# A change to a kernel

A Trainium2 kernel in Tile for eight cores. Each change is traced through the code before it is run; then its result is given, and at the end why.

## The inputs

From the reference program:

~~~python
D_MODEL = 1024
BATCH = 1
SEQ = 1024
DEPTH = 1
N_META = 16
SSM_WIDTH = 1024
SSM_GROUP = 16
SSM_GROUPS = SSM_WIDTH // SSM_GROUP
SSM_STATE = 64
DT_MIN = 1e-3
DT_MAX = 1e-1
HGRN_WIDTH = 1024
HGRN_HEAD_DIM = 128
HGRN_HEADS = HGRN_WIDTH // HGRN_HEAD_DIM
HGRN_CHUNK = 16
D_FF = 2816
CONV_WIDTH = 3
EPS = 1e-6
IN_COLS = SSM_WIDTH + 4 * HGRN_WIDTH + 2 * D_MODEL
kernel_name = 'hybrid_s5_hgrn2_gated_merge_block'
_drawn_inputs = setup_float32
def setup_float32(seed: int = 0) -> dict:
    key = jax.random.key(0)
    ks = jax.random.split(key, 24)
    f32 = jnp.float32
    def nrm(k, shape, scale):
        return jax.random.normal(k, shape, f32) * scale
    n_idx = jnp.arange(SSM_STATE, dtype=f32)
    return {
        'x': nrm(ks[0], (BATCH, SEQ, D_MODEL), 1.0),
        'meta_tokens': nrm(ks[1], (N_META, D_MODEL), 1.0),
        'mix_norm_g': 1.0 + nrm(ks[2], (DEPTH, D_MODEL), 0.02),
        'w_in': nrm(ks[3], (DEPTH, D_MODEL, IN_COLS), D_MODEL ** -0.5),
        'ssm_lambda_re': -0.5 + nrm(ks[4], (DEPTH, SSM_GROUPS, SSM_STATE), 0.01),
        'ssm_lambda_im': math.pi * n_idx + nrm(ks[5], (DEPTH, SSM_GROUPS, SSM_STATE), 0.01),
        'ssm_log_dt': jax.random.uniform(ks[6], (DEPTH, SSM_GROUPS), f32, math.log(DT_MIN), math.log(DT_MAX)),
        'ssm_b_re': nrm(ks[7], (DEPTH, SSM_GROUPS, SSM_STATE, SSM_GROUP), (2 * SSM_GROUP) ** -0.5),
        'ssm_b_im': nrm(ks[8], (DEPTH, SSM_GROUPS, SSM_STATE, SSM_GROUP), (2 * SSM_GROUP) ** -0.5),
        'ssm_c_re': nrm(ks[9], (DEPTH, SSM_GROUPS, SSM_GROUP, SSM_STATE), SSM_STATE ** -0.5),
        'ssm_c_im': nrm(ks[10], (DEPTH, SSM_GROUPS, SSM_GROUP, SSM_STATE), SSM_STATE ** -0.5),
        'ssm_d': nrm(ks[11], (DEPTH, SSM_WIDTH), 1.0),
        'ssm_w_glu': nrm(ks[12], (DEPTH, SSM_WIDTH, SSM_WIDTH), SSM_WIDTH ** -0.5),
        'w_ssm_proj': nrm(ks[13], (DEPTH, SSM_WIDTH, D_MODEL), SSM_WIDTH ** -0.5),
        'hgrn_lb_logits': nrm(ks[14], (DEPTH + 1, HGRN_WIDTH), 0.1),
        'hgrn_norm_g': 1.0 + nrm(ks[15], (DEPTH, HGRN_HEAD_DIM), 0.02),
        'w_hgrn_proj': nrm(ks[16], (DEPTH, HGRN_WIDTH, D_MODEL), HGRN_WIDTH ** -0.5),
        'w_out': nrm(ks[17], (DEPTH, D_MODEL, D_MODEL), D_MODEL ** -0.5),
        'ffn_norm_g': 1.0 + nrm(ks[18], (DEPTH, D_MODEL), 0.02),
        'w_up': nrm(ks[19], (DEPTH, D_MODEL, 2 * D_FF), D_MODEL ** -0.5),
        'conv_w': nrm(ks[20], (DEPTH, CONV_WIDTH, 2 * D_FF), CONV_WIDTH ** -0.5),
        'conv_b': nrm(ks[21], (DEPTH, 2 * D_FF), 0.01),
        'w_down': nrm(ks[22], (DEPTH, D_FF, D_MODEL), D_FF ** -0.5),
        'final_norm_g': 1.0 + nrm(ks[23], (D_MODEL,), 0.02),
    }
def setup_float32(seed=0):
    import zlib
    import numpy as np
    out = dict(_drawn_inputs(seed))
    spreads = {}
    factors = {'mix_norm_g': 3.572,
     'ssm_lambda_re': 64.0,
     'ssm_lambda_im': 25.256,
     'ssm_log_dt': 25.84,
     'ssm_b_re': 36.152,
     'ssm_b_im': 35.768,
     'ssm_c_re': 35.968,
     'ssm_c_im': 35.872,
     'hgrn_norm_g': 8.0,
     'ffn_norm_g': 12.265,
     'conv_b': 23.195,
     'final_norm_g': 8.447}
    for name, (base, spread) in spreads.items():
        noise = np.random.default_rng([zlib.crc32(name.encode()), seed]).standard_normal(out[name].shape)
        drawn = base * np.exp(spread * noise) if base else spread * noise
        out[name] = __import__('jax').numpy.asarray(drawn.astype(out[name].dtype))
    for name, factor in factors.items():
        out[name] = (out[name] * factor).astype(out[name].dtype)
    return out
def setup_inputs():
    return {k: jnp.asarray(v).astype(jnp.bfloat16) for k, v in setup_float32(0).items()}
~~~

## The kernel

This version passes the check below. Parts that the changes do not touch are left out, as marked.

~~~python
import math
import ml_dtypes
import numpy as np
import concourse.bass as bass
from concourse import mybir
from concourse.kernels.custom_comms import mesh
AF = mybir.ActivationFunctionType
ALU = mybir.AluOpType
F32 = mybir.dt.float32
BF = mybir.dt.bfloat16
MULT, ADD, SUB = ALU.mult, ALU.add, ALU.subtract
CORES = ("core_a", "core_b", "hbm")
NT = 1040
EPS = 1e-6
MAGIC = 12582912.0
TWO_PI = 2.0 * math.pi
GROUPS = [list(range(8))]
CH = [(0, 352), (352, 704), (704, 1040)]
TRIPLES = [(0, 3), (3, 6), (6, 8)]
def input_shard_spec():
    return {
        "ssm_lambda_re": (None, CORES, None),
        "ssm_lambda_im": (None, CORES, None),
        "ssm_log_dt": (None, CORES),
        "ssm_b_re": (None, CORES, None, None),
        "ssm_b_im": (None, CORES, None, None),
        "ssm_c_re": (None, CORES, None, None),
        "ssm_c_im": (None, CORES, None, None),
        "ssm_d": (None, CORES),
        "hgrn_lb_logits": (None, CORES),
    }
def _constants():
    f = np.zeros((128, 144), np.float32)
    f[:, 0:9] = np.arange(9)
# ... lines 35 to 45 left out
def kernel(tc, ins, outs):
    nc = tc.nc
    V, A, G, T, S = nc.vector, nc.scalar, nc.gpsimd, nc.tensor, nc.sync
# ... lines 49 to 52 left out
    cf_d = nc.inline_tensor(cf_np, name="cst_f")
    cb_d = nc.inline_tensor(cb_np, name="cst_b")
    loads = []
    def wload(dst, src):
        d = S.dma_start(out=dst, in_=src)
        if len(loads) >= 2:
            tc.add_manual_dep(
                d.ins,
                loads[-2].ins.name,
                mybir.DependencyInfo(mybir.DependencyClass.Sync, mybir.DependencyReason.DATA),
                reason="limit loads in flight",
            )
        loads.append(d)
        return d
    keep = tc.alloc_tile_pool(name="keep", bufs=1)
    psum = tc.alloc_tile_pool(name="psum", bufs=8, space=bass.MemoryType.PSUM)
    arena = tc.alloc_tile_pool(name="arena", bufs=1)
    W_, X_, A_ = 0, 65536, 113152
    offs_ = {}
    def region(base, items):
        for name, size in items:
            offs_[name] = base
            base += (size + 31) // 32 * 32
        return base
    region(W_, [("wglu", 16384), ("wsp", 16384), ("whp", 16384), ("wout", 16384)])
    region(W_, [("dn1", 8192), ("dn2", 8192), ("dn3", 8192), ("dn4", 8192), ("dn5", 8192), ("dn0", 8192)])
# ... lines 79 to 91 left out
    end_a = region(
        A_,
        [("b0", 4160), ("b1", 4160), ("b2", 4160), ("b3", 4160), ("b4", 4160), ("b5", 4608), ("b6", 4608)]
        + [("va0", 1568), ("vb0", 1568), ("va1", 1568), ("vb1", 1568), ("Wc", 2080), ("Ws", 2080)]
        + [("rstd", 4160), ("sinT", 2080), ("cosT", 2080), ("sel", 4096), ("XT", 4160), ("M12", 4608)]
        + [("Tm", 2048), ("X", 2304), ("BZ", 3840), ("uT", 2080), ("U", 2080)]
        + [("Yg", 2080), ("kk_", 2304), ("yT", 2080), ("smask", 2080)]
        + [("prm", 160), ("mk", 288), ("u9", 288)]
        + [("bR", 256), ("bI", 256), ("crow", 512), ("vrow", 256), ("lr", 128), ("li", 128)]
        + [("ld", 32), ("dsk", 32), ("dt8", 32), ("tau8", 64), ("cwr", 512), ("em", 160), ("rho", 128), ("rst", 64)],
    )
    for alias, name in (
        [("u130", "b0"), ("rt", "b1"), ("rt2", "b2"), ("fs", "b0"), ("fsg", "b1"), ("lf", "b2"), ("cum", "b3")]
        + [("cc", "b4"), ("ma", "b5"), ("mb", "b6"), ("st", "b3"), ("xa", "b3"), ("xb", "b4"), ("oT", "b0"), ("ors", "b1"), ("sc", "X")]
        + [("vt", "BZ"), ("yb", "uT"), ("osq", "U"), ("sendB", "Yg"), ("sq0", "Yg"), ("sq1", "XT")]
    ):
        offs_[alias] = offs_[name]
    region(offs_["b5"], [("qz", 2080), ("kraw", 2080)])
    region(offs_["b6"], [("ogs", 2080)])
    region(offs_["b2"], [("eq", 2080), ("ek", 2080)])
    region(offs_["XT"], [("kt", 2080), ("qt", 2080)])
    region(offs_["sinT"], [(f"sg{i}", 512) for i in range(4)] + [(f"sp{i}", 256) for i in range(6)])
    end_b = region(
        A_,
# ... lines 116 to 119 left out
    class _Arena:
        def __init__(self):
            self.turn = {}
        def tile(self, shape, dtype, name, tag=None, bufs=1):
            key = name
            if bufs > 1:
                n = self.turn.get(name, 0)
                self.turn[name] = n + 1
                key = f"{name}{n % bufs}"
            return arena.tile(shape, dtype, name=f"t_{key}", tag=f"{key}_{len(self.turn)}_{self.uid()}", offset=offs_[key])
        def uid(self):
            self.turn["_"] = self.turn.get("_", 0) + 1
            return self.turn["_"]
    pa = wb = fin = pb = _Arena()
    def ps(dtype=F32):
        if dtype == F32:
            return psum.tile([128, 512], F32, tag="ps", name="ps")
        return psum.tile([128, 1024], BF, tag="ps", name="psb")
    phase = [0, [], []]
    def act(ph, o, i, func, **kw):
        assert ph >= phase[0]
        if ph > phase[0]:
            phase[:] = [ph, [], phase[1]]
        ins_ = A.preload_act_table_set(func) if isinstance(func, str) else A.activation(o, i, func, **kw)
        for before in phase[2]:
            tc.add_manual_dep(
                ins_.ins,
                before,
                mybir.DependencyInfo(mybir.DependencyClass.NoSync, mybir.DependencyReason.DATA),
                reason="function table order",
            )
        if isinstance(func, str):
            phase[2] = phase[2] + [ins_.ins.name]
        phase[1].append(ins_.ins.name)
        return ins_
    cf = keep.tile([128, 144], F32, name="cf")
    cb = keep.tile([128, 416], BF, name="cb")
    lr = pa.tile([8, 64], BF, name="lr")
    li = pa.tile([8, 64], BF, name="li")
    ld = pa.tile([8, 1], BF, name="ld")
    dsk = pa.tile([8, 16], BF, name="dsk")
    bR = pa.tile([128, 8, 16], BF, name="bR")
    bI = pa.tile([128, 8, 16], BF, name="bI")
    crow = pa.tile([128, 2, 2, 64], BF, name="crow")
    vrow = pa.tile([19, 128], BF, name="vrow")
    xT = pa.tile([128, 8, NT], BF, name="xT")
    wA = [pa.tile([128, 8, 128], BF, name=f"wA{i}") for i in range(7)]
    wv = ins["w_in"][0].rearrange("(k p) (i c) -> p k i c", p=128, i=7)
    def load_wa(i):
        S.dma_start(out=wA[i][:], in_=wv[:, :, i, bass.ds(pid * 128, 128)])
    A.dma_start_transpose(xT[:, :, 0:16], ins["meta_tokens"][:, :])
    for lo, hi in ((16, 352), (352, 704), (704, 1040)):
        A.dma_start_transpose(xT[:, :, lo:hi], ins["x"][0, lo - 16 : hi - 16, :])
    S.dma_start(out=ld[:], in_=ins["ssm_log_dt"].rearrange("o g -> g o"))
    S.dma_start(out=li[:], in_=ins["ssm_lambda_im"][0])
    S.dma_start(out=lr[:], in_=ins["ssm_lambda_re"][0])
    S.dma_start(out=vrow[0:8, :], in_=ins["mix_norm_g"].rearrange("o (k p) -> (o k) p", p=128))
    S.dma_start(out=cb[:], in_=cb_d[:, :])
    load_wa(0)
    load_wa(2)
    G.dma_start(out=vrow[8:16, :], in_=ins["ffn_norm_g"].rearrange("o (k p) -> (o k) p", p=128))
    G.dma_start(out=vrow[16:17, :], in_=ins["hgrn_norm_g"][:, :])
    G.dma_start(out=vrow[17:19, :], in_=ins["hgrn_lb_logits"][:, :])
    G.dma_start(out=dsk[:], in_=ins["ssm_d"].rearrange("o (g h) -> (o g) h", h=16))
    S.dma_start(out=cf[:], in_=cf_d[:, :])
    for h in range(2):
        S.dma_start(out=bR[64 * h : 64 * h + 64, :, :], in_=ins["ssm_b_re"][0].rearrange("g n h -> n g h"))
        S.dma_start(out=bI[64 * h : 64 * h + 64, :, :], in_=ins["ssm_b_im"][0].rearrange("g n h -> n g h"))
        G.dma_start(out=crow[:, 0, h, :], in_=ins["ssm_c_re"][0].rearrange("g h n -> (g h) n"))
        G.dma_start(out=crow[:, 1, h, :], in_=ins["ssm_c_im"][0].rearrange("g h n -> (g h) n"))
    for i in (1, 3, 5, 6, 4):
        load_wa(i)
    cwr = pa.tile([128, 2, 128], BF, name="cwr")
    S.dma_start(out=cwr[0:88, 0, :], in_=ins["conv_w"][0, 0:2, :].rearrange("j (m p) -> (j m) p", p=128))
    S.dma_start(out=cwr[0:44, 1, :], in_=ins["conv_w"][0, 2, :].rearrange("(m p) -> m p", p=128))
    S.dma_start(out=cwr[44:88, 1, :], in_=ins["conv_b"][0].rearrange("(m p) -> m p", p=128))
    ident, anti, bmask, esel = cb[:, 0:128], cb[:, 128:256], cb[:, 256:384], cb[:, 384:416]
    wglu = wb.tile([128, 8, 1024], BF, name="wglu")
    wsp = wb.tile([128, 8, 1024], BF, name="wsp")
    whp = wb.tile([128, 8, 1024], BF, name="whp")
    for t_, n_ in ((wglu, "ssm_w_glu"), (wsp, "w_ssm_proj"), (whp, "w_hgrn_proj")):
        v_ = ins[n_][0].rearrange("(k p) c -> p k c", p=128)
        for h in range(2):
# ... lines 203 to 205 left out
    def load_up(pool, j):
        t_ = pool.tile([128, 8, 2, 256], BF, name=f"up{j}")
        for u in range(2):
            wload(t_[:, :, u, :], upv[:, :, u, 256 * j : 256 * j + 256])
        up_t.append(t_)
    ones = keep.tile([128, 128], BF, name="ones")
    G.memset(ones[:], 1.0 / 1024)
    ones_v = keep.tile([128, 128], BF, name="ones_v")
    G.memset(ones_v[:], 1.0 / 128)
    halfpi = keep.tile([128, 1], F32, name="halfpi")
    G.memset(halfpi[:], 1.570796)
    epsb = keep.tile([128, 1], F32, name="epsb")
    G.memset(epsb[:], EPS)
    mhalf = keep.tile([128, 1], F32, name="mhalf")
    G.memset(mhalf[:], -0.5)
    idf = keep.tile([8, 8], F32, name="idf")
    pv = ps(BF)
    T.transpose(pv[:, 0:8], vrow[0:8, :], ident[0:8, 0:8])
    vecs = keep.tile([128, 8], F32, name="vecs")
    V.tensor_copy(vecs[:], pv[:, 0:8])
    sm = pa.tile([8, 19, 64], F32, name="sm")
    def q_(i):
        return sm[:, i, :]
    dt8 = pa.tile([8, 1], F32, name="dt8")
# ... lines 230 to 240 left out
    act(1, q_(6), q_(0), AF.Tanh, scale=0.5)
    act(1, q_(4), q_(3), AF.Sin)
    act(1, q_(5), q_(3), AF.Sin, scale=0.5)
# ... lines 244 to 263 left out
    st = pa.tile([8, 5, 128], F32, name="st")
# ... lines 265 to 270 left out
    )
    V.tensor_copy(idf[:], ident[0:8, 0:8])
    pp = ps()
    for m in range(5):
        T.transpose(pp[:, 8 * m : 8 * m + 8], st[:, m, :], idf[:])
    prm = pa.tile([128, 5, 8], F32, name="prm")
    V.tensor_copy(prm[:], pp[:, 0:40].rearrange("p (m g) -> p m g", g=8))
    xg = pa.tile([128, 8, NT], BF, name="xg")
    rstd = pa.tile([128, NT], F32, name="rstd")
    uT = pa.tile([128, NT], BF, name="uT")
    fsg = pa.tile([128, NT], F32, name="fsg")
    def mm_proj(i, lo, hi):
        p_ = ps()
        for k in range(8):
            T.matmul(p_[:, 0 : hi - lo], lhsT=wA[i][:, k, :], rhs=xg[:, k, lo:hi], start=k == 0, stop=k == 7)
        return p_[:, 0 : hi - lo]
    def x_norm(ci):
        lo, hi = CH[ci]
        n = hi - lo
        sq = pa.tile([128, 8, 352], BF, name=f"sq{ci % 2}")
        A.activation(sq[:, 0:4, 0:n], xT[:, 0:4, lo:hi], AF.Square)
        V.tensor_mul(sq[:, 4:8, 0:n], xT[:, 4:8, lo:hi], xT[:, 4:8, lo:hi])
        p_ = ps()
        for k in range(8):
            T.matmul(p_[:, 0:n], lhsT=ones[:], rhs=sq[:, k, 0:n], start=k == 0, stop=k == 7)
        act(2, rstd[:, lo:hi], p_[:, 0:n], AF.Ln, bias=epsb[:])
        act(2, rstd[:, lo:hi], rstd[:, lo:hi], AF.Exp, scale=-0.5)
        for k in range(8):
            V.scalar_tensor_tensor(
                xg[:, k, lo:hi], xT[:, k, lo:hi], vecs[:, k : k + 1], rstd[:, lo:hi], MULT, MULT
            )
        V.tensor_copy(uT[:, lo:hi], mm_proj(0, lo, hi))
    act(2, None, None, "natural_log_exp_and_others")
    x_norm(0)
    x_norm(1)
    x_norm(2)
    sel = pa.tile([128, 2, 8, 128], BF, name="sel")
    G.memset(sel[:], 0.0)
    G.tensor_copy(
        sel[:].rearrange("p b j (jj h) -> p b (j jj) h", h=16)[:, :, ::9, :],
        esel.rearrange("p (b h) -> p b h", b=2).unsqueeze(2).to_broadcast([128, 2, 8, 16]),
    )
    BZ = pa.tile([128, 8, 15, 16], BF, name="BZ")
    G.memset(BZ[:], 0.0)
    smask = pa.tile([128, NT], BF, name="smask")
    G.memset(smask[:], 1.0)
    G.memset(smask[:, 0:1], 0.0)
    G.memset(smask[:, 16:NT].rearrange("p (c t) -> p c t", t=32)[:, :, 0:1], 0.0)
    pv2 = ps(BF)
    T.transpose(pv2[:, 0:19], vrow[:, :], ident[0:19, 0:19])
    vec2 = keep.tile([128, 19], F32, name="vec2")
    V.tensor_copy(vec2[:], pv2[:, 0:19])
    lbd = keep.tile([128, 4], F32, name="lbd")
    V.tensor_sub(lbd[:, 0:1], vec2[:, 17:18], vec2[:, 18:19])
    ghalf = vec2[:, 16:17]
    pcw = ps(BF)
    for h in range(2):
        T.transpose(pcw[:, 88 * h : 88 * h + 88], cwr[0:88, h, :], ident[0:88, 0:88])
    cw = keep.tile([128, 4, 44], F32, name="cw")
    V.tensor_copy(cw[:].rearrange("p a b -> p (a b)"), pcw[:, 0:176])
    kio, offs, cio = cf[:, 0:9], cf[:, 9:13], cf[:, 13:143]
    u9 = pa.tile([128, 8, 9], F32, name="u9")
    kb = kio.unsqueeze(1).to_broadcast([128, 8, 9])
    V.tensor_tensor(u9[:], prm[:, 1, :].unsqueeze(2).to_broadcast([128, 8, 9]), kb, MULT)
    w4 = pa.tile([128, 4, 72], F32, name="w4")
    r4 = pa.tile([128, 4, 72], F32, name="r4")
    V.tensor_tensor(
        w4[:],
        u9[:].rearrange("p g k -> p (g k)").unsqueeze(1).to_broadcast([128, 4, 72]),
        offs.unsqueeze(2).to_broadcast([128, 4, 72]),
        ADD,
    )
    V.tensor_scalar(r4[:], w4[:], MAGIC, None, ADD)
    V.scalar_tensor_tensor(w4[:], r4[:], MAGIC, w4[:], SUB, SUB)
    act(3, None, None, "silu_and_others")
    act(3, r4[:], w4[:], AF.Sin, scale=-6.283184)
    tau8 = pa.tile([128, 2, 8], F32, name="tau8")
    V.tensor_scalar(tau8[:, 0, :], prm[:, 1, :], 8.0, MAGIC, MULT, ADD)
    V.tensor_scalar(tau8[:, 0, :], tau8[:, 0, :], MAGIC, None, SUB)
    V.scalar_tensor_tensor(tau8[:, 1, :], prm[:, 1, :], 8.0, tau8[:, 0, :], MULT, SUB)
    u130 = pa.tile([128, 8, 130], F32, name="u130", tag="big0")
    G.tensor_tensor(
        u130[:],
        tau8[:, 1, :].unsqueeze(2).to_broadcast([128, 8, 130]),
        cio.unsqueeze(1).to_broadcast([128, 8, 130]),
        MULT,
    )
    rt = pa.tile([128, 8, 130], F32, name="rt", tag="big1")
    rt2 = pa.tile([128, 8, 130], F32, name="rt2", tag="big2")
    sinT = pa.tile([128, 8, 130], BF, name="sinT")
    cosT = pa.tile([128, 8, 130], BF, name="cosT")
    V.tensor_scalar(rt[:], u130[:], MAGIC, None, ADD)
    V.scalar_tensor_tensor(rt[:], rt[:], MAGIC, u130[:], SUB, SUB)
    act(3, sinT[:], rt[:], AF.Sin, scale=-6.283184)
    V.tensor_scalar(rt2[:], u130[:], 0.25, MAGIC, ADD, ADD)
    V.scalar_tensor_tensor(rt2[:], rt2[:], MAGIC, u130[:], SUB, SUB)
    act(3, cosT[:], rt2[:], AF.Sin, scale=-6.283184, bias=halfpi[:])
    mk = pa.tile([128, 8, 9], F32, name="mk")
    G.tensor_tensor(mk[:], prm[:, 0, :].unsqueeze(2).to_broadcast([128, 8, 9]), kb, ALU.pow)
    P = pa.tile([128, 4, 8, 9], F32, name="P")
    V.tensor_tensor(
        P[:].rearrange("p v g k -> p v (g k)"),
        r4[:],
        mk[:].rearrange("p g k -> p (g k)").unsqueeze(1).to_broadcast([128, 4, 72]),
        MULT,
    )
    bt = pa.tile([128, 4, 128], F32, name="bt")
    B01 = pa.tile([128, 2, 8, 16], F32, name="B01")
    def b3(i):
        return bt[:, i, :].rearrange("p (g h) -> p g h", h=16)
    crb = prm[:, 2, :].unsqueeze(2).to_broadcast([128, 8, 16])
    cib = prm[:, 3, :].unsqueeze(2).to_broadcast([128, 8, 16])
    V.tensor_tensor(b3(0), bR[:], crb, MULT)
    V.tensor_tensor(b3(1), bI[:], cib, MULT)
    V.tensor_sub(B01[:, 0], b3(0), b3(1))
    V.tensor_tensor(b3(2), bI[:], crb, MULT)
    V.tensor_tensor(b3(3), bR[:], cib, MULT)
    V.tensor_add(B01[:, 1], b3(2), b3(3))
    X = pa.tile([128, 8, 8, 16], BF, name="X")
    xa = pa.tile([128, 8, 8, 16], F32, name="xa", tag="mtmp0")
    xb = pa.tile([128, 8, 8, 16], F32, name="xb", tag="mtmp1")
    for t_, vi in ((xa, 0), (xb, 1)):
        V.tensor_tensor(
            t_[:, :, 0:8, :],
            P[:, vi, :, 0:8].unsqueeze(3).to_broadcast([128, 8, 8, 16]),
            B01[:, vi].unsqueeze(2).to_broadcast([128, 8, 8, 16]),
            MULT,
        )
    V.tensor_add(X[:], xa[:, :, 0:8, :], xb[:, :, 0:8, :])
    V.tensor_copy(BZ[:, :, 7, :], X[:, :, 0, :])
    pc = ps(BF)
    for r in range(2):
        T.transpose(pc[:, 128 * r : 128 * r + 128], crow[:, r].rearrange("p d n -> p (d n)"), ident)
    CC = pa.tile([128, 2, 8, 16], F32, name="CC")
    A.activation(CC[:].rearrange("p r g h -> p (r g h)"), pc[:, 0:256], AF.Copy)
    M12 = pa.tile([128, 2, 8, 9, 16], BF, name="M12")
    for m, (va, vb, op) in enumerate(((2, 3, ADD), (3, 2, SUB))):
        ma = pa.tile([128, 8, 9, 16], F32, name="ma", tag="mtmp2")
        mb = pa.tile([128, 8, 9, 16], F32, name="mb", tag="mtmp3")
        for t_, vi, r in ((ma, va, 0), (mb, vb, 1)):
            G.tensor_tensor(
                t_[:],
                P[:, vi].unsqueeze(3).to_broadcast([128, 8, 9, 16]),
                CC[:, r].unsqueeze(2).to_broadcast([128, 8, 9, 16]),
                MULT,
            )
        G.tensor_tensor(M12[:, m], ma[:], mb[:], op)
    wout = wb.tile([128, 8, 1024], BF, name="wout")
    v_ = ins["w_out"][0].rearrange("(k p) c -> p k c", p=128)
    for h in range(2):
        wload(wout[:, 4 * h : 4 * h + 4, :], v_[:, 4 * h : 4 * h + 4, :])
    act(3, lbd[:, 1:2], lbd[:, 0:1], AF.Tanh, scale=0.5)
    V.tensor_scalar(lbd[:, 2:3], lbd[:, 1:2], -0.25, 0.25, MULT, ADD)
    V.tensor_scalar(lbd[:, 3:4], lbd[:, 1:2], 0.25, 0.75, MULT, ADD)
    for lo, hi in CH:
        act(3, fsg[:, lo:hi], mm_proj(2, lo, hi), AF.Tanh, scale=0.5)
    xown = keep.tile([128, 8, 130], BF, name="xown")
    V.tensor_copy(xown[:], xT[:, :, bass.ds(pidv * 128 + 14, 130)])
    for j in range(2):
        load_up(pa, j)
    lf = pa.tile([128, NT], F32, name="lf")
    act(4, None, None, "natural_log_exp_and_others")
    act(4, lf[:], fsg[:], AF.Ln, scale=lbd[:, 2:3], bias=lbd[:, 3:4])
    cum = pa.tile([128, NT], F32, name="cum")
    V.tensor_tensor_scan(cum[:], smask[:], lf[:], 0.0, MULT, ADD)
    kraw = pa.tile([128, NT], BF, name="kraw")
    V.tensor_scalar(kraw[:], fsg[:], -1.0, 1.0, MULT, ADD)
    px = ps(BF)
    for g in range(8):
        T.transpose(px[:, 128 * g : 128 * g + 128], X[:, g].rearrange("p k h -> p (k h)"), ident)
    XT = pa.tile([128, 2, 8, 2, 64], BF, name="XT")
    px4 = px[:].rearrange("p (g r n) -> p g r n", g=8, r=2)
    A.activation(XT[:, 0], px4, AF.Copy)
    V.tensor_copy(XT[:, 1, :, 0, :], px4[:, :, 1, :])
    V.tensor_scalar(XT[:, 1, :, 1, :], px4[:, :, 0, :], -1.0, None, MULT)
    Tm = pa.tile([128, 8, 128], BF, name="Tm")
    for hf in range(2):
        p_ = ps()
        for gg in range(4):
            g = 4 * hf + gg
# ... lines 451 to 465 left out
    U = pa.tile([128, 8, 130], BF, name="U")
    for a in range(4):
        p_ = ps()
# ... lines 469 to 478 left out
    Wc = pa.tile([128, 8, 130], BF, name="Wc")
    Ws = pa.tile([128, 8, 130], BF, name="Ws")
    G.memset(Wc[:, :, 0:1], 0.0)
    G.memset(Ws[:, :, 0:1], 0.0)
    Yg = pa.tile([128, 8, 130], BF, name="Yg")
    for g0, g1 in TRIPLES:
# ... lines 485 to 490 left out
        va = pa.tile([128, 390], F32, name="va", tag="va", bufs=2)
        vb = pa.tile([128, 390], F32, name="vb", tag="vb", bufs=2)
        V.tensor_mul(va[:, 0:n], pV[:, 0:n], cosT[:, g0:g1, :].rearrange("p g c -> p (g c)"))
        V.tensor_mul(vb[:, 0:n], pW[:, 0:n], sinT[:, g0:g1, :].rearrange("p g c -> p (g c)"))
        V.tensor_add(va[:, 0:n], va[:, 0:n], vb[:, 0:n])
        for g in range(g0, g1):
            o = 130 * (g - g0)
            V.tensor_tensor_scan(
                vb[:, o : o + 130], mk[:, g, 8:9].to_broadcast([128, 130]), va[:, o : o + 130], 0.0, MULT, ADD
            )
        vb3 = vb[:, 0:n].rearrange("p (g c) -> p g c", c=130)[:, :, 0:129]
        G.tensor_tensor(Wc[:, g0:g1, 1:130], vb3, cosT[:, g0:g1, 0:129], MULT)
        G.tensor_tensor(Ws[:, g0:g1, 1:130], vb3, sinT[:, g0:g1, 0:129], MULT)
    qz = pa.tile([128, NT], BF, name="qz")
    for lo, hi in CH:
        V.tensor_copy(qz[:, lo:hi], mm_proj(1, lo, hi))
    vt = pa.tile([128, 9, 128], BF, name="vt")
    for b0 in range(0, 9, 4):
        p_ = ps()
        b1 = min(b0 + 4, 9)
        m = 128 if b0 < 8 else 16
        for b in range(b0, b1):
            lo = 16 + 128 * b if b < 8 else 0
            for k in range(8):
                T.matmul(
                    p_[0:m, 128 * (b - b0) : 128 * (b - b0) + 128],
                    lhsT=xg[:, k, lo : lo + m],
                    rhs=wA[3][:, k, :],
                    start=k == 0,
                    stop=k == 7,
                )
        A.activation(vt[0:m, b0:b1, :].rearrange("p b d -> p (b d)"), p_[0:m, 0 : 128 * (b1 - b0)], AF.Copy)
    cumx = cum[:, 16:NT].rearrange("p (c t) -> p c t", t=32)
    cc = pa.tile([128, NT], F32, name="cc", tag="big5")
    V.tensor_scalar(cc[:, 0:16], cum[:, 0:16], cum[:, 7:8], None, SUB)
    G.tensor_tensor(
        cc[:, 16:NT].rearrange("p (c t) -> p c t", t=32), cumx, cumx[:, :, 15:16].to_broadcast([128, 32, 32]), SUB
    )
    em = pa.tile([128, 33], F32, name="em")
    rho = pa.tile([128, 32], F32, name="rho")
    V.tensor_sub(em[:, 0:1], cum[:, 15:16], cum[:, 7:8])
    V.tensor_sub(em[:, 1:33].unsqueeze(2), cumx[:, :, 31:32], cumx[:, :, 15:16])
    V.tensor_add(rho[:].unsqueeze(2), cumx[:, :, 15:16], em[:, 0:32].unsqueeze(2))
    act(4, rho[:], rho[:], AF.Exp)
    eq = pa.tile([128, NT], BF, name="eq", tag="big1")
    ek = pa.tile([128, NT], BF, name="ek", tag="big2")
    act(4, ek[:], cc[:], AF.Exp, scale=-1.0)
    act(4, eq[:], cc[:], AF.Exp)
    kt = pa.tile([128, NT], BF, name="kt")
    qt = pa.tile([128, NT], BF, name="qt")
# ... lines 541 to 547 left out
    kk_ = pa.tile([128, 9, 128], BF, name="kk_")
    A.activation(kk_[:, 0:8, :].rearrange("p b d -> p (b d)"), pk[:], AF.Copy)
    A.activation(kk_[0:16, 8, :], pk2[0:16, 0:128], AF.Copy)
    sendA = pa.tile([128, 8, 3, 130], BF, name="sendA")
    sendB = pa.tile([128, 8, 130], BF, name="sendB")
# ... lines 553 to 563 left out
        p_ = ps()
# ... lines 565 to 578 left out
    sc = pa.tile([128, 9, 128], BF, name="sc")
    for hf in range(2):
        p_ = ps()
# ... lines 582 to 590 left out
    p_ = ps()
    T.matmul(p_[0:16, 0:16], lhsT=kt[:, 0:16], rhs=qt[:, 0:16], start=True, stop=True)
    V.tensor_tensor(sc[0:16, 8, 0:16], p_[0:16, 0:16], bmask[0:16, 0:16], MULT)
    oT = pa.tile([128, NT], F32, name="oT", tag="big0")
# ... lines 595 to 599 left out
    sg = pa.tile([128, 128], F32, name="sg", tag="sg", bufs=4)
    A.activation(sg[:], pK[:, 0:128], AF.Copy)
    for hf in range(2):
# ... lines 603 to 614 left out
        for bb in range(4):
            b = 4 * hf + bb
            T.matmul(pO[:, 128 * bb : 128 * bb + 128], lhsT=vt[:, b, :], rhs=sc[:, b, :], start=bb == 0, stop=False, skip_group_check=True)
            for a in range(4):
                c = 4 * b + a
                sp = pa.tile([128, 128], BF, name="sp", tag="sp", bufs=6)
                A.activation(sp[:], sg[:], AF.Copy, scale=rho[:, c : c + 1])
                if c < 31:
                    sg2 = pa.tile([128, 128], F32, name="sg", tag="sg", bufs=4)
# ... lines 624 to 636 left out
    GCH = [(0, 16), (16, 528), (528, 1040)]
    def to_blocks(dst, lo, hi, write):
        if lo == 0:
            write(dst[:, 0:1, 0:2], 14, 16, 1)
            return
        b0 = (lo - 16) // 128
        write(dst[:, b0 : b0 + 4, 2:130], 0, 512, 4)
        nb = min(4, 7 - b0)
        write(dst[:, b0 + 1 : b0 + 1 + nb, 0:2], 126, 128, nb)
    def cols(t_, c0, c1, nb):
        if nb == 1:
            return t_[:, c0:c1].unsqueeze(1)
        if c1 - c0 == 512:
            return t_.rearrange("p (b t) -> p b t", t=128)
        return t_.rearrange("p (b t) -> p b t", t=128)[:, 0:nb, c0:c1]
    for i, slot in ((5, 1), (6, 2)):
        for lo, hi in GCH:
# ... lines 654 to 660 left out
    recvA = keep.tile([128, 8, 3, 130], BF, name="recvA")
    recvB = keep.tile([128, 8, 130], BF, name="recvB")
# ... lines 663 to 668 left out
    ogs = pa.tile([128, NT], BF, name="ogs")
    for lo, hi in GCH:
        p_ = mm_proj(4, lo, hi)
        act(6, ogs[:, lo:hi], p_, AF.Sigmoid)
        V.tensor_mul(ogs[:, lo:hi], ogs[:, lo:hi], p_)
    for j in range(2, 4):
        load_up(pa, j)
    ya = pb.tile([128, 8, 130], BF, name="ya")
    def tok_mm(w, rhs, evac):
        for c0, c1 in TRIPLES:
            p_ = ps()
            for c in range(c0, c1):
                o = 130 * (c - c0)
                for k in range(8):
                    T.matmul(p_[:, o : o + 130], lhsT=w[:, k, 128 * c : 128 * c + 128], rhs=rhs(k), start=k == 0, stop=k == 7)
            evac(p_[:, 0 : 130 * (c1 - c0)].rearrange("p (c t) -> p c t", t=130), c0, c1)
    def evac_glu(p_, c0, c1):
        sgm = pb.tile([128, 3, 130], BF, name="sgm", tag="sgm", bufs=2)
        act(6, sgm[:, 0 : c1 - c0, :], p_, AF.Sigmoid)
        V.tensor_mul(ya[:, c0:c1, :], sgm[:, 0 : c1 - c0, :], recvA[:, c0:c1, 0, :])
    tok_mm(wglu, lambda k: recvA[:, k, 0, :], evac_glu)
    act(7, None, None, "natural_log_exp_and_others")
    osq = pa.tile([128, NT], BF, name="osq")
    ors = pa.tile([128, NT], F32, name="ors")
    for lo, hi in GCH:
        n = hi - lo
        A.activation(osq[:, lo:hi], oT[:, lo:hi], AF.Square)
        p_ = ps()
# ... lines 697 to 710 left out
    m1 = pb.tile([128, 8, 130], F32, name="m1")
    mg = pb.tile([128, 8, 130], BF, name="mg")
    tok_mm(wsp, lambda k: ya[:, k, :], lambda p_, c0, c1: V.tensor_mul(m1[:, c0:c1, :], p_, recvA[:, c0:c1, 1, :]))
    def evac_h(p_, c0, c1):
        m2 = pb.tile([128, 3, 130], F32, name="m2", tag="m2", bufs=2)
        V.tensor_mul(m2[:, 0 : c1 - c0, :], p_, recvA[:, c0:c1, 2, :])
        G.tensor_tensor(mg[:, c0:c1, :], m2[:, 0 : c1 - c0, :], m1[:, c0:c1, :], ADD)
    tok_mm(whp, lambda k: recvB[:, k, :], evac_h)
    h2 = pb.tile([128, 8, 130], F32, name="h2")
    h2b = pb.tile([128, 8, 128], BF, name="h2b")
    hsq = pb.tile([128, 8, 130], BF, name="hsq")
    def evac_o(p_, c0, c1):
        V.tensor_add(h2[:, c0:c1, :], p_, xown[:, c0:c1, :])
        A.activation(hsq[:, c0:c1, :], h2[:, c0:c1, :], AF.Square)
        G.tensor_copy(h2b[:, c0:c1, :], h2[:, c0:c1, 2:130])
    tok_mm(wout, lambda k: mg[:, k, :], evac_o)
    p_ = ps()
    for k in range(8):
        T.matmul(p_[:, 0:130], lhsT=ones[:], rhs=hsq[:, k, :], start=k == 0, stop=k == 7)
    r2 = pb.tile([128, 130], F32, name="r2")
    act(7, r2[:], p_[:, 0:130], AF.Ln, bias=epsb[:])
    act(7, r2[:], r2[:], AF.Exp, scale=-0.5)
    z2 = pb.tile([128, 8, 130], BF, name="z2")
    for k in range(8):
        V.scalar_tensor_tensor(z2[:, k, :], h2[:, k, :], vec2[:, 8 + k : 9 + k], r2[:], MULT, MULT)
    gB = fin.tile([128, 1024], BF, name="gB")
# ... lines 737 to 739 left out
    for j in range(6):
        f0, f1 = 4 * j, min(4 * j + 4, 22)
        t_ = pa.tile([128, 4, 1024], BF, name=f"dn{j}")
        wload(t_[:, 0 : f1 - f0, :], dnv[:, f0:f1, :])
        dn_t.append(t_)
    hid = fin.tile([128, 22, 128], BF, name="hid")
    for ft in range(22):
        w_ = up_t[ft // 2]
        co = 128 * (ft % 2)
        p_ = ps()
        for u in range(2):
            for k in range(8):
                T.matmul(p_[:, 130 * u : 130 * u + 130], lhsT=w_[:, k, u, co : co + 128], rhs=z2[:, k, :], start=k == 0, stop=k == 7)
        cv = fin.tile([128, 2, 128], F32, name="cv", tag="cv", bufs=3)
        for u in range(2):
            m = ft + 22 * u
            b_ = 130 * u
            A.activation(cv[:, u, :], p_[:, b_ + 2 : b_ + 130], AF.Identity, scale=cw[:, 2, m : m + 1], bias=cw[:, 3, m : m + 1])
            V.scalar_tensor_tensor(cv[:, u, :], p_[:, b_ + 1 : b_ + 129], cw[:, 1, m : m + 1], cv[:, u, :], MULT, ADD)
            V.scalar_tensor_tensor(cv[:, u, :], p_[:, b_ : b_ + 128], cw[:, 0, m : m + 1], cv[:, u, :], MULT, ADD)
        sl = fin.tile([128, 128], F32, name="sl", tag="sl", bufs=3)
# ... lines 761 to 767 left out
    for ft in range(22):
        for n in range(2):
            T.matmul(pd[n][:], lhsT=hid[:, ft, :], rhs=dn_t[ft // 4][:, ft % 4, 512 * n : 512 * n + 512], start=False, stop=ft == 21, skip_group_check=True)
    ss = fin.tile([128, 4], F32, name="ss")
    for n in range(2):
        junk = fin.tile([128, 512], BF, name="junk", tag="junk", bufs=2)
        A.activation(junk[:], pd[n][:], AF.Square, accum_out=ss[:, n : n + 1])
    V.tensor_add(ss[:, 2:3], ss[:, 0:1], ss[:, 1:2])
    V.tensor_scalar(ss[:, 2:3], ss[:, 2:3], 1.0 / 1024, EPS, MULT, ADD)
    G.tensor_tensor(ss[:, 3:4], ss[:, 2:3], mhalf[:], ALU.pow)
    ot = fin.tile([128, 1024], BF, name="ot")
    for n in range(2):
        V.scalar_tensor_tensor(ot[:, 512 * n : 512 * n + 512], pd[n][:], ss[:, 3:4], gB[:, 512 * n : 512 * n + 512], MULT, MULT)
    every = fin.tile([128, 8, 1024], BF, name="every")
    mesh.tile_mesh_allgather_device(tc, every[:], ot[:], "R p f -> S p R f", replica_groups=GROUPS)
    S.dma_start(out=out[0].rearrange("(r p) f -> p r f", r=8), in_=every[:])
    arena.release()
    psum.release()
    keep.release()
~~~

## The check

Each version is built for the chip and then run in the instruction-level simulator with its race detector on. The run must end, and the outputs must be finite and agree with the reference within bounds. A version can fail by a data race, a semaphore race, a deadlock, NaN or inf, wrong values, a read of memory that it has not written, or a refusal by the build. The simulator fills memory that was never written with NaN and refuses most reads of bytes that still belong to an earlier tile. Tile gives a tile its slot at its first write; tiles of one tag take their slots in the order in which the code first writes them, while other ready work may be reordered; a deadlock over slots is found when the kernel is built.

## Change 1, to the kernel above

~~~diff
--- before.py
+++ after.py
@@ -65,7 +65,8 @@
         loads.append(d)
         return d
     keep = tc.alloc_tile_pool(name="keep", bufs=1)
-    psum = tc.alloc_tile_pool(name="psum", bufs=8, space=bass.MemoryType.PSUM)
+    psum = tc.alloc_tile_pool(name="psum", bufs=5, space=bass.MemoryType.PSUM)
+    psumf = tc.alloc_tile_pool(name="psumf", bufs=3, space=bass.MemoryType.PSUM)
     arena = tc.alloc_tile_pool(name="arena", bufs=1)
     W_, X_, A_ = 0, 65536, 113152
     offs_ = {}
@@ -103,7 +104,7 @@
     for alias, name in (
         [("u130", "b0"), ("rt", "b1"), ("rt2", "b2"), ("fs", "b0"), ("fsg", "b1"), ("lf", "b2"), ("cum", "b3")]
         + [("cc", "b4"), ("ma", "b5"), ("mb", "b6"), ("st", "b3"), ("xa", "b3"), ("xb", "b4"), ("oT", "b0"), ("ors", "b1"), ("sc", "X")]
-        + [("vt", "BZ"), ("yb", "uT"), ("osq", "U"), ("sendB", "Yg"), ("sq0", "Yg"), ("sq1", "XT")]
+        + [("vt", "BZ"), ("yb", "uT"), ("osq", "U"), ("sendB", "Yg"), ("sq0", "Yg"), ("sq1", "b0")]
     ):
         offs_[alias] = offs_[name]
     region(offs_["b5"], [("qz", 2080), ("kraw", 2080)])
@@ -152,6 +153,8 @@
             phase[2] = phase[2] + [ins_.ins.name]
         phase[1].append(ins_.ins.name)
         return ins_
+    def pf():
+        return psumf.tile([128, 512], F32, tag="pf", name="pf")
     cf = keep.tile([128, 144], F32, name="cf")
     cb = keep.tile([128, 416], BF, name="cb")
     lr = pa.tile([8, 64], BF, name="lr")
@@ -167,26 +170,29 @@
     wv = ins["w_in"][0].rearrange("(k p) (i c) -> p k i c", p=128, i=7)
     def load_wa(i):
         S.dma_start(out=wA[i][:], in_=wv[:, :, i, bass.ds(pid * 128, 128)])
-    A.dma_start_transpose(xT[:, :, 0:16], ins["meta_tokens"][:, :])
-    for lo, hi in ((16, 352), (352, 704), (704, 1040)):
-        A.dma_start_transpose(xT[:, :, lo:hi], ins["x"][0, lo - 16 : hi - 16, :])
+    def load_x(lo, hi):
+        S.dma_start_transpose(xT[:, :, lo:hi], ins["x"][0, lo - 16 : hi - 16, :])
     S.dma_start(out=ld[:], in_=ins["ssm_log_dt"].rearrange("o g -> g o"))
-    S.dma_start(out=li[:], in_=ins["ssm_lambda_im"][0])
-    S.dma_start(out=lr[:], in_=ins["ssm_lambda_re"][0])
-    S.dma_start(out=vrow[0:8, :], in_=ins["mix_norm_g"].rearrange("o (k p) -> (o k) p", p=128))
-    S.dma_start(out=cb[:], in_=cb_d[:, :])
+    S.dma_start_transpose(xT[:, :, 0:16], ins["meta_tokens"][:, :])
+    A.dma_start(out=li[:], in_=ins["ssm_lambda_im"][0])
+    A.dma_start(out=lr[:], in_=ins["ssm_lambda_re"][0])
+    G.dma_start(out=vrow[0:8, :], in_=ins["mix_norm_g"].rearrange("o (k p) -> (o k) p", p=128))
+    A.dma_start(out=cb[:], in_=cb_d[:, :])
+    A.dma_start(out=cf[:], in_=cf_d[:, :])
+    load_x(16, 352)
     load_wa(0)
+    load_x(352, 704)
     load_wa(2)
+    load_x(704, 1040)
+    G.dma_start(out=dsk[:], in_=ins["ssm_d"].rearrange("o (g h) -> (o g) h", h=16))
     G.dma_start(out=vrow[8:16, :], in_=ins["ffn_norm_g"].rearrange("o (k p) -> (o k) p", p=128))
     G.dma_start(out=vrow[16:17, :], in_=ins["hgrn_norm_g"][:, :])
     G.dma_start(out=vrow[17:19, :], in_=ins["hgrn_lb_logits"][:, :])
-    G.dma_start(out=dsk[:], in_=ins["ssm_d"].rearrange("o (g h) -> (o g) h", h=16))
-    S.dma_start(out=cf[:], in_=cf_d[:, :])
     for h in range(2):
-        S.dma_start(out=bR[64 * h : 64 * h + 64, :, :], in_=ins["ssm_b_re"][0].rearrange("g n h -> n g h"))
-        S.dma_start(out=bI[64 * h : 64 * h + 64, :, :], in_=ins["ssm_b_im"][0].rearrange("g n h -> n g h"))
         G.dma_start(out=crow[:, 0, h, :], in_=ins["ssm_c_re"][0].rearrange("g h n -> (g h) n"))
         G.dma_start(out=crow[:, 1, h, :], in_=ins["ssm_c_im"][0].rearrange("g h n -> (g h) n"))
+        G.dma_start(out=bR[64 * h : 64 * h + 64, :, :], in_=ins["ssm_b_re"][0].rearrange("g n h -> n g h"))
+        G.dma_start(out=bI[64 * h : 64 * h + 64, :, :], in_=ins["ssm_b_im"][0].rearrange("g n h -> n g h"))
     for i in (1, 3, 5, 6, 4):
         load_wa(i)
     cwr = pa.tile([128, 2, 128], BF, name="cwr")
@@ -279,8 +285,8 @@
     rstd = pa.tile([128, NT], F32, name="rstd")
     uT = pa.tile([128, NT], BF, name="uT")
     fsg = pa.tile([128, NT], F32, name="fsg")
-    def mm_proj(i, lo, hi):
-        p_ = ps()
+    def mm_proj(i, lo, hi, bank=None):
+        p_ = (bank or pf)()
         for k in range(8):
             T.matmul(p_[:, 0 : hi - lo], lhsT=wA[i][:, k, :], rhs=xg[:, k, lo:hi], start=k == 0, stop=k == 7)
         return p_[:, 0 : hi - lo]
@@ -288,46 +294,22 @@
         lo, hi = CH[ci]
         n = hi - lo
         sq = pa.tile([128, 8, 352], BF, name=f"sq{ci % 2}")
-        A.activation(sq[:, 0:4, 0:n], xT[:, 0:4, lo:hi], AF.Square)
-        V.tensor_mul(sq[:, 4:8, 0:n], xT[:, 4:8, lo:hi], xT[:, 4:8, lo:hi])
+        A.activation(sq[:, 0:5, 0:n], xT[:, 0:5, lo:hi], AF.Square)
+        V.tensor_mul(sq[:, 5:8, 0:n], xT[:, 5:8, lo:hi], xT[:, 5:8, lo:hi])
+        for k in range(5, 8):
+            A.activation(xg[:, k, lo:hi], xT[:, k, lo:hi], AF.Copy, scale=vecs[:, k : k + 1])
         p_ = ps()
         for k in range(8):
             T.matmul(p_[:, 0:n], lhsT=ones[:], rhs=sq[:, k, 0:n], start=k == 0, stop=k == 7)
         act(2, rstd[:, lo:hi], p_[:, 0:n], AF.Ln, bias=epsb[:])
         act(2, rstd[:, lo:hi], rstd[:, lo:hi], AF.Exp, scale=-0.5)
-        for k in range(8):
+        for k in range(5, 8):
+            G.tensor_tensor(xg[:, k, lo:hi], xg[:, k, lo:hi], rstd[:, lo:hi], MULT)
+        for k in range(5):
             V.scalar_tensor_tensor(
                 xg[:, k, lo:hi], xT[:, k, lo:hi], vecs[:, k : k + 1], rstd[:, lo:hi], MULT, MULT
             )
-        V.tensor_copy(uT[:, lo:hi], mm_proj(0, lo, hi))
-    act(2, None, None, "natural_log_exp_and_others")
-    x_norm(0)
-    x_norm(1)
-    x_norm(2)
-    sel = pa.tile([128, 2, 8, 128], BF, name="sel")
-    G.memset(sel[:], 0.0)
-    G.tensor_copy(
-        sel[:].rearrange("p b j (jj h) -> p b (j jj) h", h=16)[:, :, ::9, :],
-        esel.rearrange("p (b h) -> p b h", b=2).unsqueeze(2).to_broadcast([128, 2, 8, 16]),
-    )
-    BZ = pa.tile([128, 8, 15, 16], BF, name="BZ")
-    G.memset(BZ[:], 0.0)
-    smask = pa.tile([128, NT], BF, name="smask")
-    G.memset(smask[:], 1.0)
-    G.memset(smask[:, 0:1], 0.0)
-    G.memset(smask[:, 16:NT].rearrange("p (c t) -> p c t", t=32)[:, :, 0:1], 0.0)
-    pv2 = ps(BF)
-    T.transpose(pv2[:, 0:19], vrow[:, :], ident[0:19, 0:19])
-    vec2 = keep.tile([128, 19], F32, name="vec2")
-    V.tensor_copy(vec2[:], pv2[:, 0:19])
-    lbd = keep.tile([128, 4], F32, name="lbd")
-    V.tensor_sub(lbd[:, 0:1], vec2[:, 17:18], vec2[:, 18:19])
-    ghalf = vec2[:, 16:17]
-    pcw = ps(BF)
-    for h in range(2):
-        T.transpose(pcw[:, 88 * h : 88 * h + 88], cwr[0:88, h, :], ident[0:88, 0:88])
-    cw = keep.tile([128, 4, 44], F32, name="cw")
-    V.tensor_copy(cw[:].rearrange("p a b -> p (a b)"), pcw[:, 0:176])
+        V.tensor_copy(uT[:, lo:hi], mm_proj(0, lo, hi, ps))
     kio, offs, cio = cf[:, 0:9], cf[:, 9:13], cf[:, 13:143]
     u9 = pa.tile([128, 8, 9], F32, name="u9")
     kb = kio.unsqueeze(1).to_broadcast([128, 8, 9])
@@ -342,29 +324,9 @@
     )
     V.tensor_scalar(r4[:], w4[:], MAGIC, None, ADD)
     V.scalar_tensor_tensor(w4[:], r4[:], MAGIC, w4[:], SUB, SUB)
-    act(3, None, None, "silu_and_others")
-    act(3, r4[:], w4[:], AF.Sin, scale=-6.283184)
-    tau8 = pa.tile([128, 2, 8], F32, name="tau8")
-    V.tensor_scalar(tau8[:, 0, :], prm[:, 1, :], 8.0, MAGIC, MULT, ADD)
-    V.tensor_scalar(tau8[:, 0, :], tau8[:, 0, :], MAGIC, None, SUB)
-    V.scalar_tensor_tensor(tau8[:, 1, :], prm[:, 1, :], 8.0, tau8[:, 0, :], MULT, SUB)
-    u130 = pa.tile([128, 8, 130], F32, name="u130", tag="big0")
-    G.tensor_tensor(
-        u130[:],
-        tau8[:, 1, :].unsqueeze(2).to_broadcast([128, 8, 130]),
-        cio.unsqueeze(1).to_broadcast([128, 8, 130]),
-        MULT,
-    )
-    rt = pa.tile([128, 8, 130], F32, name="rt", tag="big1")
-    rt2 = pa.tile([128, 8, 130], F32, name="rt2", tag="big2")
-    sinT = pa.tile([128, 8, 130], BF, name="sinT")
-    cosT = pa.tile([128, 8, 130], BF, name="cosT")
-    V.tensor_scalar(rt[:], u130[:], MAGIC, None, ADD)
-    V.scalar_tensor_tensor(rt[:], rt[:], MAGIC, u130[:], SUB, SUB)
-    act(3, sinT[:], rt[:], AF.Sin, scale=-6.283184)
-    V.tensor_scalar(rt2[:], u130[:], 0.25, MAGIC, ADD, ADD)
-    V.scalar_tensor_tensor(rt2[:], rt2[:], MAGIC, u130[:], SUB, SUB)
-    act(3, cosT[:], rt2[:], AF.Sin, scale=-6.283184, bias=halfpi[:])
+    act(1, r4[:], w4[:], AF.Sin, scale=-6.283184)
+    act(2, None, None, "natural_log_exp_and_others")
+    x_norm(0)
     mk = pa.tile([128, 8, 9], F32, name="mk")
     G.tensor_tensor(mk[:], prm[:, 0, :].unsqueeze(2).to_broadcast([128, 8, 9]), kb, ALU.pow)
     P = pa.tile([128, 4, 8, 9], F32, name="P")
@@ -374,6 +336,25 @@
         mk[:].rearrange("p g k -> p (g k)").unsqueeze(1).to_broadcast([128, 4, 72]),
         MULT,
     )
+    pc = ps(BF)
+    for r in range(2):
+        T.transpose(pc[:, 128 * r : 128 * r + 128], crow[:, r].rearrange("p d n -> p (d n)"), ident)
+    CC = pa.tile([128, 2, 8, 16], F32, name="CC")
+    A.activation(CC[:].rearrange("p r g h -> p (r g h)"), pc[:, 0:256], AF.Copy)
+    M12 = pa.tile([128, 2, 8, 9, 16], BF, name="M12")
+    def m_mats(m, va, vb, op):
+        ma = pa.tile([128, 8, 9, 16], F32, name="ma", tag="mtmp2")
+        mb = pa.tile([128, 8, 9, 16], F32, name="mb", tag="mtmp3")
+        for t_, vi, r in ((ma, va, 0), (mb, vb, 1)):
+            G.tensor_tensor(
+                t_[:],
+                P[:, vi].unsqueeze(3).to_broadcast([128, 8, 9, 16]),
+                CC[:, r].unsqueeze(2).to_broadcast([128, 8, 9, 16]),
+                MULT,
+            )
+        G.tensor_tensor(M12[:, m], ma[:], mb[:], op)
+    m_mats(0, 2, 3, ADD)
+    x_norm(1)
     bt = pa.tile([128, 4, 128], F32, name="bt")
     B01 = pa.tile([128, 2, 8, 16], F32, name="B01")
     def b3(i):
@@ -397,24 +378,54 @@
             MULT,
         )
     V.tensor_add(X[:], xa[:, :, 0:8, :], xb[:, :, 0:8, :])
+    x_norm(2)
+    sel = pa.tile([128, 2, 8, 128], BF, name="sel")
+    G.memset(sel[:], 0.0)
+    G.tensor_copy(
+        sel[:].rearrange("p b j (jj h) -> p b (j jj) h", h=16)[:, :, ::9, :],
+        esel.rearrange("p (b h) -> p b h", b=2).unsqueeze(2).to_broadcast([128, 2, 8, 16]),
+    )
+    BZ = pa.tile([128, 8, 15, 16], BF, name="BZ")
+    G.memset(BZ[:], 0.0)
+    smask = pa.tile([128, NT], BF, name="smask")
+    G.memset(smask[:], 1.0)
+    G.memset(smask[:, 0:1], 0.0)
+    G.memset(smask[:, 16:NT].rearrange("p (c t) -> p c t", t=32)[:, :, 0:1], 0.0)
     V.tensor_copy(BZ[:, :, 7, :], X[:, :, 0, :])
-    pc = ps(BF)
-    for r in range(2):
-        T.transpose(pc[:, 128 * r : 128 * r + 128], crow[:, r].rearrange("p d n -> p (d n)"), ident)
-    CC = pa.tile([128, 2, 8, 16], F32, name="CC")
-    A.activation(CC[:].rearrange("p r g h -> p (r g h)"), pc[:, 0:256], AF.Copy)
-    M12 = pa.tile([128, 2, 8, 9, 16], BF, name="M12")
-    for m, (va, vb, op) in enumerate(((2, 3, ADD), (3, 2, SUB))):
-        ma = pa.tile([128, 8, 9, 16], F32, name="ma", tag="mtmp2")
-        mb = pa.tile([128, 8, 9, 16], F32, name="mb", tag="mtmp3")
-        for t_, vi, r in ((ma, va, 0), (mb, vb, 1)):
-            G.tensor_tensor(
-                t_[:],
-                P[:, vi].unsqueeze(3).to_broadcast([128, 8, 9, 16]),
-                CC[:, r].unsqueeze(2).to_broadcast([128, 8, 9, 16]),
-                MULT,
-            )
-        G.tensor_tensor(M12[:, m], ma[:], mb[:], op)
+    tau8 = pa.tile([128, 2, 8], F32, name="tau8")
+    V.tensor_scalar(tau8[:, 0, :], prm[:, 1, :], 8.0, MAGIC, MULT, ADD)
+    V.tensor_scalar(tau8[:, 0, :], tau8[:, 0, :], MAGIC, None, SUB)
+    V.scalar_tensor_tensor(tau8[:, 1, :], prm[:, 1, :], 8.0, tau8[:, 0, :], MULT, SUB)
+    u130 = pa.tile([128, 8, 130], F32, name="u130", tag="big0")
+    G.tensor_tensor(
+        u130[:],
+        tau8[:, 1, :].unsqueeze(2).to_broadcast([128, 8, 130]),
+        cio.unsqueeze(1).to_broadcast([128, 8, 130]),
+        MULT,
+    )
+    m_mats(1, 3, 2, SUB)
+    rt = pa.tile([128, 8, 130], F32, name="rt", tag="big1")
+    rt2 = pa.tile([128, 8, 130], F32, name="rt2", tag="big2")
+    sinT = pa.tile([128, 8, 130], BF, name="sinT")
+    cosT = pa.tile([128, 8, 130], BF, name="cosT")
+    V.tensor_scalar(rt[:], u130[:], MAGIC, None, ADD)
+    V.scalar_tensor_tensor(rt[:], rt[:], MAGIC, u130[:], SUB, SUB)
+    act(3, None, None, "silu_and_others")
+    act(3, sinT[:], rt[:], AF.Sin, scale=-6.283184)
+    A.activation(rt2[:], rt[:], AF.Abs)
+    act(3, cosT[:], rt2[:], AF.Sin, scale=-6.283184, bias=halfpi[:])
+    pv2 = ps(BF)
+    T.transpose(pv2[:, 0:19], vrow[:, :], ident[0:19, 0:19])
+    vec2 = keep.tile([128, 19], F32, name="vec2")
+    V.tensor_copy(vec2[:], pv2[:, 0:19])
+    lbd = keep.tile([128, 4], F32, name="lbd")
+    V.tensor_sub(lbd[:, 0:1], vec2[:, 17:18], vec2[:, 18:19])
+    ghalf = vec2[:, 16:17]
+    pcw = ps(BF)
+    for h in range(2):
+        T.transpose(pcw[:, 88 * h : 88 * h + 88], cwr[0:88, h, :], ident[0:88, 0:88])
+    cw = keep.tile([128, 4, 44], F32, name="cw")
+    V.tensor_copy(cw[:].rearrange("p a b -> p (a b)"), pcw[:, 0:176])
     wout = wb.tile([128, 8, 1024], BF, name="wout")
     v_ = ins["w_out"][0].rearrange("(k p) c -> p k c", p=128)
     for h in range(2):
@@ -423,7 +434,7 @@
     V.tensor_scalar(lbd[:, 2:3], lbd[:, 1:2], -0.25, 0.25, MULT, ADD)
     V.tensor_scalar(lbd[:, 3:4], lbd[:, 1:2], 0.25, 0.75, MULT, ADD)
     for lo, hi in CH:
-        act(3, fsg[:, lo:hi], mm_proj(2, lo, hi), AF.Tanh, scale=0.5)
+        act(3, fsg[:, lo:hi], mm_proj(2, lo, hi, ps), AF.Tanh, scale=0.5)
     xown = keep.tile([128, 8, 130], BF, name="xown")
     V.tensor_copy(xown[:], xT[:, :, bass.ds(pidv * 128 + 14, 130)])
     for j in range(2):
@@ -435,6 +446,25 @@
     V.tensor_tensor_scan(cum[:], smask[:], lf[:], 0.0, MULT, ADD)
     kraw = pa.tile([128, NT], BF, name="kraw")
     V.tensor_scalar(kraw[:], fsg[:], -1.0, 1.0, MULT, ADD)
+    qz = pa.tile([128, NT], BF, name="qz")
+    for lo, hi in CH:
+        V.tensor_copy(qz[:, lo:hi], mm_proj(1, lo, hi))
+    vt = pa.tile([128, 9, 128], BF, name="vt")
+    for b0 in range(0, 9, 4):
+        p_ = pf()
+        b1 = min(b0 + 4, 9)
+        m = 128 if b0 < 8 else 16
+        for b in range(b0, b1):
+            lo = 16 + 128 * b if b < 8 else 0
+            for k in range(8):
+                T.matmul(
+                    p_[0:m, 128 * (b - b0) : 128 * (b - b0) + 128],
+                    lhsT=xg[:, k, lo : lo + m],
+                    rhs=wA[3][:, k, :],
+                    start=k == 0,
+                    stop=k == 7,
+                )
+        A.activation(vt[0:m, b0:b1, :].rearrange("p b d -> p (b d)"), p_[0:m, 0 : 128 * (b1 - b0)], AF.Copy)
     px = ps(BF)
     for g in range(8):
         T.transpose(px[:, 128 * g : 128 * g + 128], X[:, g].rearrange("p k h -> p (k h)"), ident)
@@ -501,25 +531,6 @@
         vb3 = vb[:, 0:n].rearrange("p (g c) -> p g c", c=130)[:, :, 0:129]
         G.tensor_tensor(Wc[:, g0:g1, 1:130], vb3, cosT[:, g0:g1, 0:129], MULT)
         G.tensor_tensor(Ws[:, g0:g1, 1:130], vb3, sinT[:, g0:g1, 0:129], MULT)
-    qz = pa.tile([128, NT], BF, name="qz")
-    for lo, hi in CH:
-        V.tensor_copy(qz[:, lo:hi], mm_proj(1, lo, hi))
-    vt = pa.tile([128, 9, 128], BF, name="vt")
-    for b0 in range(0, 9, 4):
-        p_ = ps()
-        b1 = min(b0 + 4, 9)
-        m = 128 if b0 < 8 else 16
-        for b in range(b0, b1):
-            lo = 16 + 128 * b if b < 8 else 0
-            for k in range(8):
-                T.matmul(
-                    p_[0:m, 128 * (b - b0) : 128 * (b - b0) + 128],
-                    lhsT=xg[:, k, lo : lo + m],
-                    rhs=wA[3][:, k, :],
-                    start=k == 0,
-                    stop=k == 7,
-                )
-        A.activation(vt[0:m, b0:b1, :].rearrange("p b d -> p (b d)"), p_[0:m, 0 : 128 * (b1 - b0)], AF.Copy)
     cumx = cum[:, 16:NT].rearrange("p (c t) -> p c t", t=32)
     cc = pa.tile([128, NT], F32, name="cc", tag="big5")
     V.tensor_scalar(cc[:, 0:16], cum[:, 0:16], cum[:, 7:8], None, SUB)
@@ -676,7 +687,7 @@
     ya = pb.tile([128, 8, 130], BF, name="ya")
     def tok_mm(w, rhs, evac):
         for c0, c1 in TRIPLES:
-            p_ = ps()
+            p_ = pf()
             for c in range(c0, c1):
                 o = 130 * (c - c0)
                 for k in range(8):
@@ -746,7 +757,7 @@
     for ft in range(22):
         w_ = up_t[ft // 2]
         co = 128 * (ft % 2)
-        p_ = ps()
+        p_ = ps() if ft % 2 else pf()
         for u in range(2):
             for k in range(8):
                 T.matmul(p_[:, 130 * u : 130 * u + 130], lhsT=w_[:, k, u, co : co + 128], rhs=z2[:, k, :], start=k == 0, stop=k == 7)
@@ -782,5 +793,6 @@
     mesh.tile_mesh_allgather_device(tc, every[:], ot[:], "R p f -> S p R f", replica_groups=GROUPS)
     S.dma_start(out=out[0].rearrange("(r p) f -> p r f", r=8), in_=every[:])
     arena.release()
+    psumf.release()
     psum.release()
     keep.release()
~~~

### Trace

1. Hunks in order.
- Pools: `psum` goes from 8 banks to 5, and `psumf` gets 3.
- `sq1` moves from `XT` to `b0`.
- `pf()` is new.
- Loads: the transposes go to S, and small loads go to A and G.
- `mm_proj` takes `bank`, default `pf`.
- `x_norm`: squares split 5/3. For k = 5..7 a scaled Copy on A is followed by a multiply on G.
- The Sin of `r4` moves to phase 1. The `x_norm` calls, M12 and the tables interleave.
- cosT comes from `AF.Abs`.
- The vec2/cw transposes move later. `qz` and `vt` move before `px`.
- `tok_mm` and even `ft` use `pf`.
- `psumf.release()` is added.

2. Banks. Each `ps` or `pf` tile is one 2 KiB bank, so 5 + 3 = 8, the whole of PSUM. Creation order is keep, psum, psumf, arena; release is the reverse. `pf` is defined before its first call. Space closes.

3. Does `sq1` at `b0` hit live data? The tile is 8·352·2 = 5632 bytes, so it covers `b0` (4160) and 1472 bytes of `b1`. Residents of those bytes by name are `u130`, `rt`, `fsg` and `oT`, all first written after `x_norm(2)` in the code. The old place no longer fits: 5632 from `XT` runs 1472 bytes into M12, which `m_mats(0, 2, 3, ADD)` now writes before `x_norm(1)`. `sq0` at `Yg` covers 2080 + 2304 + 2080 = 6464 and holds 5632. Chunk 0 and chunk 2 are separate tiles there; the second waits for the first's matmuls.

4. Could `u130` be written before `sq1`, since its inputs are only `tau8` and `cio`? Then `rt` would wait for its phase 3 Sin, which waits for all phase 2 acts, including chunk 1's Ln, which needs `sq1`: a cycle. Against this, `sq1`'s Square needs only xT columns 352:704 and carries no phase edge, while `u130` waits for `prm`, at the end of a long chain of small operations and transposes. The code also writes `sq1` first. The cycle needs an inversion that no printed line forces.

5. Loads. All four transposes are now on S, so there is one transposing stream. The Trainium skill says two transposing streams can corrupt each other and that the plain DMA transpose is HWDGE only; S satisfies both. The chunks 0:16, 16:352, 352:704, 704:1040 cover 1040 columns. Every moved load keeps its destination: ld, li, lr, vrow 0:8, cb, cf, dsk, vrow 8:19, crow, bR, bI. Semaphores come from tracked accesses.

6. `x_norm`, chunk 0, lo = 0, hi = 352. A squares k = 0..4, V squares 5..7, and the ones matmul sums all eight. A writes `xg[:, 5..7]` as x·g with `scale=vecs[:, k : k + 1]`, a [128,1] pointer; `vecs` is written beforehand. G multiplies in place by `rstd`, all in SBUF, legal for G. V writes k = 0..4. Thus 0..7 are all written before `mm_proj(0, lo, hi, ps)`. Chunk 1 (352:704) and chunk 2 (704:1040, n = 336) repeat it. The value is unchanged apart from one extra bf16 rounding on three of eight slices, about the size of the rounding xg already had.

7. Phases. `act(1, r4[:], w4[:], AF.Sin, ...)` precedes `act(2, None, None, ...)`, so the printed assertion order 1, 2, 3 holds; acts in the omitted 230-240 preceded an `act(2)` in the old code too. The exp/ln load waits for every phase 1 act, and "silu_and_others" for every phase 2 act, so Sin and Ln never meet the wrong table. Copy, Square and Abs carry no phase; the Trainium skill says the cheap functions, abs and copy among them, are in every set.

8. cosT. `rt` = round(u) − u, within [−0.5, 0.5]. `A.activation(rt2[:], rt[:], AF.Abs)`, then sin(π/2 − 2π·|rt|) = cos(2πu). At |rt| = 0 this is 1, at 0.25 it is 0, at 0.5 it is −1. The argument stays within [−π/2, π/2]. `sinT` reads the same `rt` unaltered.

9. SSM names. P needs r4 and mk, both before it. `CC` is written before `m_mats(0)`. `m_mats(1, 3, 2, SUB)` repeats the old second trip. BZ is cleared before `V.tensor_copy(BZ[:, :, 7, :], ...)`. vec2 is written before lbd and `z2`, and cw before the FFN. P, bt, B01 and CC have offsets in omitted lines; their readers still precede the `wout` load.

10. `vt` shares `BZ`'s offset and is now written ahead of Tm, whose body (451-465) is left out and presumably reads BZ. Does `vt` overwrite it? A slot is given at first write, and BZ is released only after all its accessors, so the vt Copy waits for those readers. Can they run? `px` and the printed Tm `p_` use `ps`; `qz` takes 3 `pf` banks, and vt the next 3 (b0 = 0, 4, 8). The waiting vt banks are therefore not in Tm's pool, and XT's Copy on A does not need vt. Other ready work passes the waiting Copy, and the later pf users come after it. No cycle closes here.

11. `qz` at `b5` shares bytes with the second `ma`. In the code, `m_mats(1)` comes first, and qz waits for that `ma`'s release. If the schedule gave `b5` to qz in the gap after the first `ma`, M12 would be held up until `qt` is formed, and `qt` lies over XT; with Tm's banks ahead in `ps` order this could lock. Which half of M12 Tm reads is not printed. The inversion goes against the written order, so it stays a risk.

12. Five `ps` banks. Printed demands are small: a sum and a projection in `x_norm`, pV and pW per triple, pO with pK, two pd banks at the end. The FFN alternates, odd `ft` in ps and even in pf, so pd leaves 3 ps banks. The state loop's full count (603-636) is not printed. `tok_mm` uses pf one triple at a time, each evacuated.

13. Weighing. No certain fault was found. The riskiest new access is the vt write over BZ; it is closed by release before reuse, together with `p_ = pf()`, which keeps its waiting banks away from `ps`. Next come steps 4 and 11, both possible slot deadlocks under an inverted schedule. Values are preserved. The forecast is a pass, with a build-time deadlock as the main alternative.

Verdict before the run: it passes the check (chance of passing: 66 in 100).

### Result

The version passed the check.

## Why change 1 passed

A near version deadlocked:

~~~text
concourse.bass_interp.DeadlockException: Deadlock detected!
Tile t_sq1_299 (needed by I-300, InstActivation from kernel.py::297) is waiting for a slot of tag 'sq1_1_39' of pool 'arena' (bufs=1); live tiles on the bytes of that tag's free slots: t_M12_293.
Tile t_up0_463 (needed by I-464, InstDMACopy from kernel.py::57) is waiting for a slot of tag 'up0_1_58' of pool 'arena' (bufs=1); live tiles on the bytes of that tag's free slots: t_xT_120.
If tiles on the same bytes must be live at the same time, give one of them other bytes, for example with offset= or a larger ring window.
[cut]
~~~

From that version to this one:

~~~diff
--- before.py
+++ after.py
@@ -105,5 +105,5 @@
         [("u130", "b0"), ("rt", "b1"), ("rt2", "b2"), ("fs", "b0"), ("fsg", "b1"), ("lf", "b2"), ("cum", "b3")]
         + [("cc", "b4"), ("ma", "b5"), ("mb", "b6"), ("st", "b3"), ("xa", "b3"), ("xb", "b4"), ("oT", "b0"), ("ors", "b1"), ("sc", "X")]
-        + [("vt", "BZ"), ("yb", "uT"), ("osq", "U"), ("sendB", "Yg"), ("sq0", "Yg"), ("sq1", "XT")]
+        + [("vt", "BZ"), ("yb", "uT"), ("osq", "U"), ("sendB", "Yg"), ("sq0", "Yg"), ("sq1", "b0")]
     ):
         offs_[alias] = offs_[name]
~~~

The easiest place to break is `sq1`. It is `[128, 8, 352]` in BF, 5632 bytes, so at `XT` (4160 bytes) it would run 1472 bytes into `M12`. The kernel before the change could stand that, since `x_norm(0)` to `x_norm(2)` all came before `M12`. The change writes `m_mats(0, 2, 3, ADD)` ahead of `x_norm(1)`, so `M12` is already live when `sq1`, which only `x_norm(1)` uses, is due.

The near version differs only in `("sq1", "XT")`, and its message names the pair: `t_sq1_299` waits, live `t_M12_293`. `M12` cannot be released there: `m_mats(1, 3, 2, SUB)` still has to write it and its readers come later. Those readers are not printed; likely they need `U`, built from `uT`, whose middle columns need this very `sq1`. `up0` waiting for `t_xT_120` fits: `x_norm(1)` and `x_norm(2)` still have to read `xT`.

`("sq1", "b0")` puts the 5632 bytes on `b0` and 1472 bytes of `b1`. The printed tiles there (`u130`, `rt`, `fsg`, `oT`, `ors`) are first written after `x_norm(2)` in the code. The deciding rule comes from the message: tiles on the same bytes cannot be live together. The deadlock was found at build, so that version never ran.

On a chip. No chip run of this version is shown, and a pass in the simulator leaves that open.

The trace in hindsight. The forecast was right. Step 3 decided it: it found that `sq1` at `XT` "runs 1472 bytes into M12", already written before `x_norm(1)`, and that `b0` avoids this. Its list is false: "Residents of those bytes by name are `u130`, `rt`, `fsg` and `oT`". Besides `sq1`, the aliases on `b0` and `b1` are six, with `fs` and `ors` too; `ors` is written later still and `fs` has no printed tile, so the conclusion stands for the printed names. The `end_b` region also starts at `A_`, where `b0` lies, and its items are left out. Step 12 is right that the state loop's full count is not printed, but its range is loose: the gaps are 603 to 614 and 624 to 636, with matmuls printed between.

Steps 7, 9, 10, 11 and 12 rested partly on left-out lines: acts, offsets, readers of BZ and M12, the pO, pK and pd banks. The pass settles for this build the slot doubts of steps 4 and 11.

To carry over. When a change moves the first write of a long-lived tile ahead of a scratch tile's use, add up the scratch tile's bytes from its offset and check whether they reach the long-lived one; if its release depends on that scratch, the build deadlocks.
